# A change to a kernel

A Trainium2 kernel in Tile. Each change is traced through the code before it is run; then its result is given, and at the end why.

## The inputs

From the reference program:

~~~python
D_MODEL = 1024
BATCH = 1
SEQ = 512
DEPTH = 2
DEC_BATCH = 8
DEC_SEQ = 4
PAST_LEN = 1024
PAGE_SIZE = 128
N_A_LAYERS = DEPTH // 2
N_B_LAYERS = DEPTH - N_A_LAYERS
SSM_INNER = 2 * D_MODEL
SSM_HEAD_DIM = 64
SSM_HEADS = SSM_INNER // SSM_HEAD_DIM
SSM_GROUPS = 4
SSM_HEADS_PER_GROUP = SSM_HEADS // SSM_GROUPS
SSM_STATE = 128
CONV_WIDTH = 4
CONV_DIM = SSM_INNER + 2 * SSM_GROUPS * SSM_STATE
SSM_CHUNK = 128
SSM_IN_DIM = SSM_INNER + CONV_DIM + SSM_HEADS
ATT_HEAD_DIM = 128
KV_HEADS = D_MODEL // ATT_HEAD_DIM
WINDOWS = (128, 512, 2048)
DILATIONS = (1, 4, 16)
N_DIL_GROUPS = len(WINDOWS)
Q_HEADS = N_DIL_GROUPS * KV_HEADS
Q_WIDTH = Q_HEADS * ATT_HEAD_DIM
ATT_WIDTH = KV_HEADS * ATT_HEAD_DIM
B_IN_DIM = Q_WIDTH + ATT_WIDTH
WINDOW_MAX = max(WINDOWS)
N_BUCKETS = 32
MAX_DISTANCE = WINDOW_MAX
NORM_EPS = 1e-5
NEG_INF = -1e30
kernel_name = "yoco_ssd_dilated_window_step"
_drawn_inputs = setup_inputs
def setup_inputs(seed: int = 0) -> dict:
    key = jax.random.key(seed)
    ks = jax.random.split(key, 24)
    nrm = jax.random.normal
    f32 = jnp.float32
    n_old = min(WINDOW_MAX, PAST_LEN)
    dt0 = jnp.exp(jax.random.uniform(ks[0], (N_A_LAYERS, SSM_HEADS), f32)
                  * (math.log(0.1) - math.log(0.001)) + math.log(0.001))
    return {
        "x_prompt": nrm(ks[1], (BATCH, SEQ, D_MODEL), f32),
        "x_sample": nrm(ks[2], (DEC_BATCH, DEC_SEQ, D_MODEL), f32),
        "state_ssm": 0.5 * nrm(ks[3], (N_A_LAYERS, DEC_BATCH, SSM_HEADS, SSM_HEAD_DIM, SSM_STATE), f32),
        "state_conv": nrm(ks[4], (N_A_LAYERS, DEC_BATCH, CONV_WIDTH - 1, CONV_DIM), f32),
        "cache_kv": nrm(ks[5], (DEC_BATCH, n_old, 2, KV_HEADS, ATT_HEAD_DIM), f32),
        "a_norm": 1.0 + 0.02 * nrm(ks[6], (N_A_LAYERS, D_MODEL), f32),
        "a_w_in": nrm(ks[7], (N_A_LAYERS, D_MODEL, SSM_IN_DIM), f32) * D_MODEL ** -0.5,
        "a_conv_w": nrm(ks[8], (N_A_LAYERS, CONV_WIDTH, CONV_DIM), f32) * CONV_WIDTH ** -0.5,
        "a_conv_b": 0.02 * nrm(ks[9], (N_A_LAYERS, CONV_DIM), f32),
        "a_dt_bias": dt0 + jnp.log(-jnp.expm1(-dt0)),
        "a_A_log": jnp.log(jax.random.uniform(ks[10], (N_A_LAYERS, SSM_HEADS), f32, 1.0, 16.0)),
        "a_D": 1.0 + 0.02 * nrm(ks[11], (N_A_LAYERS, SSM_HEADS), f32),
        "a_gate_norm": 1.0 + 0.02 * nrm(ks[12], (N_A_LAYERS, SSM_INNER), f32),
        "a_w_out": nrm(ks[13], (N_A_LAYERS, SSM_INNER, D_MODEL), f32) * SSM_INNER ** -0.5,
        "rel_bias": 0.5 * nrm(ks[14], (N_BUCKETS, Q_HEADS), f32),
        "kv_norm": 1.0 + 0.02 * nrm(ks[15], (D_MODEL,), f32),
        "w_kv": nrm(ks[16], (D_MODEL, 2 * ATT_WIDTH), f32) * D_MODEL ** -0.5,
        "b_norm": 1.0 + 0.02 * nrm(ks[17], (N_B_LAYERS, D_MODEL), f32),
        "b_w_in": nrm(ks[18], (N_B_LAYERS, D_MODEL, B_IN_DIM), f32) * D_MODEL ** -0.5,
        "b_w_out": nrm(ks[19], (N_B_LAYERS, ATT_WIDTH, D_MODEL), f32) * ATT_WIDTH ** -0.5,
        "final_norm": 1.0 + 0.02 * nrm(ks[20], (D_MODEL,), f32),
    }
def setup_inputs(seed=0):
    import zlib
    import numpy as np
    out = dict(_drawn_inputs(seed))
    spreads = {}
    factors = {'a_D': 5.432, 'a_gate_norm': 4.046, 'kv_norm': 2.857, 'b_norm': 8.0, 'final_norm': 2.95}
    for name, (base, spread) in spreads.items():
        noise = np.random.default_rng([zlib.crc32(name.encode()), seed]).standard_normal(out[name].shape)
        drawn = base * np.exp(spread * noise) if base else spread * noise
        out[name] = __import__('jax').numpy.asarray(drawn.astype(out[name].dtype))
    for name, factor in factors.items():
        out[name] = (out[name] * factor).astype(out[name].dtype)
    return out
~~~

## The kernel

This version passes the check below. Parts that the changes do not touch are left out, as marked.

~~~python
import math
from contextlib import ExitStack
import numpy as np
import concourse.bacc as bacc
import concourse.bass as bass
import concourse.tile as tile
from concourse import mybir
from concourse._compat import with_exitstack
from concourse.masks import make_identity
F32 = mybir.dt.float32
F32R = mybir.dt.float32r
AF = mybir.ActivationFunctionType
ALU = mybir.AluOpType
AX = mybir.AxisListType
D = 1024
SEQ = 512
NB = 8
TS = 4
T = SEQ + NB * TS
HA = 256
HB = T - HA
KD = D // 128
NH = 32
HP = 64
NG = 4
NST = 128
# ... lines 27 to 29 left out
ATH = 8
PAST = 1024
NU = 640
# ... lines 33 to 36 left out
EPS = 1e-5
NEG = -1e30
SLAB = 13
Z_AT = {1: range(2, 4), 2: range(4, 6), 3: range(6, 16)}
IN_ORDER = []
for _g in range(4):
    IN_ORDER += [("x", 16 + _g), ("x", 20 + _g)] + [("x", 4 * _g + _i) for _i in range(4)]
    if _g == 0:
        IN_ORDER[3:3] = [("z", 0), ("z", 1)]
    IN_ORDER += [("z", _i) for _i in Z_AT.get(_g, ())]
OCN, SKIP = 2, 1
# ... lines 48 to 54 stand in the diff
    large = 16 + (np.log(nf / np.float32(16.0)) / np.float32(math.log(2048 / 16)) * np.float32(16.0)).astype(np.int32)
    return np.where(n < 16, n, np.minimum(large, 31))
def _one_hot(dist, valid):
    oh = np.zeros((33, dist.size), np.float32)
    d = np.where(valid, dist, 0).reshape(-1)
    v = valid.reshape(-1)
    col = np.arange(d.size)
    oh[_bucket(d)[v], col[v]] = 1.0
    oh[32, col[~v]] = 1.0
    return oh
def _union():
    low = np.arange(512)
    return np.concatenate([low[low % 16 < TS], np.arange(512, PAST)])
def _bias_one_hots():
    r = np.arange(4)[:, None, None, None]
    pb = np.arange(2)[None, :, None, None]
# ... lines 71 to 81 left out
    for dil, nw in ((1, 128), (4, 128), (16, 128)):
        for t in range(TS):
            dd = PAST + t - pos
            smp.append(_one_hot(dd, (dd >= 0) & (dd % dil == 0) & (dd // dil <= nw)))
    return np.concatenate(parts, 1), np.stack(smp, 1)
def _consts():
# ... lines 88 to 99 left out
    hl = np.zeros((128, 6), np.float32)
    for c, lo in ((0, (row >= 8) & (row < 12)), (2, (row >= 4) & (row < 8)), (4, np.arange(128) >= 33)):
        hl[:, c] = lo
        hl[:, c + 1] = 1 - 2 * lo
    cst = np.concatenate([tri, sm.reshape(128, 16), sel.reshape(128, 16), hl], 1)
    return np.ascontiguousarray(cst), seg
@with_exitstack
def tile_yoco_step(
    ctx: ExitStack,
    tc: tile.TileContext,
    xT, w_in, w_dt, w_out, wkv, wb, wo, gains, convp, dconst, dskip, sconv, s0, ck, cv,
    rel, ohp, ohs, cst, seg,
    yT, kvT, convT, ssmP, ssmS,
):
    nc = tc.nc
    dma = nc.sync.dma_start
# ... lines 116 to 120 left out
    def mm(*a, **k):
        pin(nc.tensor.matmul(*a, **k))
# ... lines 123 to 125 left out
    slab = ctx.enter_context(tc.tile_pool(name="slab", bufs=SLAB))
    wpool = ctx.enter_context(tc.tile_pool(name="wpool", bufs=2))
    psum = ctx.enter_context(tc.tile_pool(name="psum", bufs=1, space=bass.MemoryType.PSUM))
    dram = ctx.enter_context(tc.tile_pool(name="dram", bufs=1, space=bass.MemoryType.DRAM))
    def half(name, dt=F32, shape=(128, 4, T)):
        return slab.tile(list(shape), dt, name=name, tag="s")
    def pj(name, cols=512):
        return psum.tile([128, cols], F32, name=name, tag="pj", bufs=3)
    def pss(name, shape=(128, 512)):
        return psum.tile(list(shape), F32, name=name, tag="ss", bufs=5)
    def f32(ap):
        return ap.bitcast(F32)
# ... lines 138 to 142 left out
    g_a, g_gate, g_kv, g_b, g_f = gn[:, 0:8], gn[:, 8:24], gn[:, 24:32], gn[:, 32:40], gn[:, 40:48]
# ... lines 144 to 158 left out
    def fetch_w(src):
        raw = wpool.tile([128, 8, 128], F32, name="wraw", bufs=3)
        dma(raw, src)
        return raw
    def split_w(raw, both=None, lo_eng=nc.vector, fixed=False):
        if both is None:
            hi = wpool.tile([128, 8, 128], F32R, name="whi", bufs=2)
            lo = wpool.tile([128, 8, 128], F32R, name="wlo", bufs=2)
        else:
            hi, lo = both[:, 0], both[:, 1]
        a = nc.scalar.activation(hi, raw, AF.Copy)
        b = lo_eng.tensor_tensor(lo, raw, f32(hi), op=ALU.subtract)
# ... lines 171 to 173 left out
        return hi, lo
    def load_w(src, both=None, lo_eng=nc.vector):
        raw = fetch_w(src)
        with tc.high_priority():
            return split_w(raw, both, lo_eng)
    def hi_lo_rows(out, src, c, rows=128):
        nc.scalar.activation(out, src, AF.Copy, scale=hls[0:rows, c + 1:c + 2])
        nc.vector.scalar_tensor_tensor(out, src, hls[0:rows, c:c + 1], f32(out), op0=ALU.mult, op1=ALU.add)
    def thrice(dst, src):
        nc.gpsimd.tensor_copy(dst[:, :, 0:3 * TS].rearrange("p b (r c) -> p b r c", r=3),
                              src.rearrange("p (b c) -> p b c", c=TS)[:, :, None, :].to_broadcast([128, src.shape[1] // TS, 3, TS]))
    def proj_steps(p, ws, act_h, act_l, c0, c1, k0=0, k1=None):
        n = len(ws) * 8
        o = p[:, 0:c1 - c0]
        for k in range(k0, n if k1 is None else k1):
            hi, lo = ws[k // 8]
            ah, al = act_h[k // 4][:, k % 4, c0:c1], act_l[k // 4][:, k % 4, c0:c1]
            mm(o, hi[:, k % 8, :], ah, start=k == 0, stop=False)
            yield
            mm(o, hi[:, k % 8, :], al, start=False, stop=False)
            yield
            mm(o, lo[:, k % 8, :], ah, start=False, stop=k == n - 1)
            yield
    def full(*a, **k):
        for _ in proj_steps(*a, **k):
            pass
    BLK = (0, 128, 256, 384, T - 128)
    def ms_add(ms, sq, inv, first, last):
        for b, c0 in enumerate(BLK):
            mm(ms[:, b:b + 1], sq[:, c0:c0 + 128], inv, start=first and b == 0, stop=last, skip_group_check=True)
    def rstd_of(ms):
# ... lines 205 to 207 left out
        dgl = half("dg", shape=(128, 4, 136))
# ... lines 209 to 214 left out
        mm(ra.rearrange("p (a b) -> p a b", a=4), ones, dg, start=True, stop=True)
        mm(rb[:, 0:32].rearrange("p (a b) -> p a b", a=4), ones, dl, start=True, stop=True)
        rs = const.tile([128, T], F32, name="rstd", tag="rstd", bufs=2)
        nc.scalar.copy(rs[:, 0:SEQ], ra)
        nc.vector.tensor_copy(rs[:, SEQ:T], rb[:, 0:32])
        return rs
    def rstd_fin(ms, n, b0s, dg, scale=1.0, later=False, keep=lambda ins: ins):
        nb = len(b0s)
        sd = const.tile([128, 5], F32, name="sd", bufs=2)
        keep(nc.scalar.activation(sd[:, 0:nb], ms[:, 0:nb], AF.Sqrt, bias=epst, scale=scale))
        keep(nc.vector.reciprocal(sd[:, 0:nb], sd[:, 0:nb]))
        for b, b0 in enumerate(b0s):
            w = min(128, n - 128 * b)
            keep(nc.vector.tensor_scalar(dg[:, 128 * b:128 * b + w], ident[:, 128 - w:128], sd[:, b:b + 1], None,
                                         op0=ALU.mult))
        def spread():
            rp = pss("rp")
            mm(rp[:, 0:n], ones, dg[:, 0:n], start=True, stop=True)
            return rp
        return spread if later else spread()
    h1d = dram.tile([128, KD, T], F32, name="h1d")
    bvd = dram.tile([8, 32, VN], F32, name="bvd")
    bsd = dram.tile([8, 3, TS, SK], F32, name="bsd")
    aed = dram.tile([2, 128, 128], F32, name="aed")
# ... lines 239 to 244 stand in the diff
    actx = ExitStack()
    wk = actx.enter_context(tc.tile_pool(name="wk_a", bufs=2))
    ac = actx.enter_context(tc.tile_pool(name="ac", bufs=1))
    def tt(name, cols=T):
        return wk.tile([128, cols], F32, name=name, tag="t", bufs=4)
    x_h = [half("xh0", F32R), half("xh1", F32R)]
    x_l = [half("xl0", F32R), half("xl1", F32R)]
    w_raw = [fetch_w(w_in[0])]
    for i in range(2):
        dma(x_t[i][:, :, HA:T], xT[:, 4 * i:4 * i + 4, HA:T])
    w_raw += [fetch_w(w_in[i]) for i in (1, 2)]
    wd = wk.tile([128, 8, 32], F32, name="wd", bufs=1)
    dma(wd, w_dt)
    dcs = ac.tile([128, 2], F32, name="dcs")
    dma(dcs, dconst)
    tm = half("tm").rearrange("p a b -> p (a b)")
    segm = tm[:, 0:136]
    dma(segm, seg)
    cvp = ac.tile([128, NCT, 5], F32, name="cvp")
    dma(cvp, convp)
    scv = ac.tile([128, NCT, NB, 3], F32, name="scv")
    dma(scv, sconv)
    dsk = ac.tile([128, 16], F32, name="dsk")
    dma(dsk, dskip)
    cvo = ac.tile([128, NCT, 27], F32, name="cvo")
    sqx = [half("sqx0"), half("sqx1")]
    def by_row(t, c0):
        return t[:, c0:c0 + NB * TS].rearrange("p (b c) -> p b c", c=TS)
    def conv_in(ti, pa):
        cb = tt("cb", 3 + SEQ + NB * 7)
# ... lines 275 to 277 left out
        nc.scalar.copy(cb[:, 3:3 + HA], pa[:, 0:HA])
        return cb, cs
    def conv_in2(cbs, pb):
        cb, cs = cbs
        nc.scalar.copy(cb[:, 3 + HA:3 + SEQ], pb[:, 0:SEQ - HA])
        nc.scalar.copy(cs[:, :, 3:7], by_row(pb, SEQ - HA))
# ... lines 284 to 288 left out
    def x_sum(i, k, n, first_, last):
        c0, c1 = ((0, HA), (HA, T))[i]
        for kk in range(k, k + n):
            mm(msx[i][:, 0:c1 - c0], ones, part(sqx, kk, c0, c1), start=first_ and kk == k, stop=last and kk == k + n - 1)
    def x_rstd(i):
        c0, c1 = ((0, HA), (HA, T))[i]
        hold(nc.scalar.activation(rs_x[:, c0:c1], msx[i][:, 0:c1 - c0], AF.Sqrt, bias=epst, scale=1.0 / D))
    def x_inv(c0, c1):
        hold(nc.vector.reciprocal(rs_x[:, c0:c1], rs_x[:, c0:c1]))
    def x_mul(k, c0, c1):
        xk = part(x_t, k, c0, c1)
        hold(nc.vector.scalar_tensor_tensor(xk, xk, g_a[:, k:k + 1], rs_x[:, c0:c1], op0=ALU.mult, op1=ALU.mult))
    def x_high(k, c0, c1):
        hold(nc.scalar.activation(part(x_h, k, c0, c1), part(x_t, k, c0, c1), AF.Copy))
    def x_low(k, c0, c1):
        hold(nc.vector.tensor_tensor(part(x_l, k, c0, c1), part(x_t, k, c0, c1), f32(part(x_h, k, c0, c1)), op=ALU.subtract))
    def passes(p, w, c0, c1, high=True, low=True, between=None):
        hi, lo = w
        o = p[:, 0:c1 - c0]
        for k in range(KD if high else 0):
            mm(o, hi[:, k, :], part(x_h, k, c0, c1), start=k == 0, stop=False)
            mm(o, hi[:, k, :], part(x_l, k, c0, c1), start=False, stop=False)
            if between:
                between(k)
        for k in range(KD if low else 0):
            mm(o, lo[:, k, :], part(x_h, k, c0, c1), start=False, stop=k == KD - 1)
    pinned[0] = True
    wps = pss("wps")
    for _ in range(10):
        mm(wps[:, 0:128], ones, ones, start=True, stop=True)
# ... lines 319 to 327 left out
    hi = wpool.tile([128, 8, 128], F32R, name="whi", bufs=2)
    lo = wpool.tile([128, 8, 128], F32R, name="wlo", bufs=2)
# ... lines 330 to 344 left out
    hold(nc.vector.tensor_tensor(lo, w_raw[0], f32(hi), op=ALU.subtract))
# ... lines 346 to 363 left out
        pb = pj("pb")
# ... lines 365 to 374 left out
    def dt_proj():
        dp[0] = pss("dp")
        for k in range(KD):
            for j in range(4):
                xk = x_t[k // 4][:, k % 4, :]
                o = dp[0][32 * j:32 * j + 32]
                mm(o[:, 0:128], wd[:, k, :], xk[:, 128 * j:128 * j + 128], start=k == 0, stop=False, skip_group_check=True)
                mm(o[:, 128:136], wd[:, k, :], xk[:, SEQ + 8 * j:SEQ + 8 * j + 8], start=False, stop=k == KD - 1,
                   skip_group_check=True)
# ... lines 384 to 401 left out
        for c0, n, w in ((0, 1, 128), (128, 2, TS)):
# ... lines 403 to 443 left out
    def conv_out(ti, cbs, out):
# ... lines 445 to 452 left out
        th = cb[:, 0:n]
# ... lines 454 to 473 left out
    def conv_tile(ti, w):
        pa, pb = pj("pa"), pj("pb")
# ... lines 476 to 482 left out
    def z_tile(zi, w):
# ... lines 484 to 486 left out
        th = tt("zth")
        for c0, c1 in ((0, HA), (HA, T)):
# ... lines 489 to 502 left out
    def gate_mul_a(g, i):
        vi, uz = v_t[g][:, i, :], uz_t[g][:, i, :]
        last = g == 3
        (nc.vector if last else nc.gpsimd).tensor_tensor(vi, vi, uz, op=ALU.mult)
# ... lines 507 to 513 left out
    def ssm_chunk(g, c):
# ... lines 515 to 525 left out
        nc.scalar.activation(m_t, m_t, AF.Exp, scale=-1.0)
# ... lines 527 to 532 left out
        bt = wk.tile([128, 128], F32, name="btok")
# ... lines 534 to 573 left out
    def ssm_quad(g, q):
# ... lines 575 to 593 left out
        for jp in range(2):
            s_t.append(wk.tile([128, 2, 512], F32, name="s0", bufs=2))
# ... lines 596 to 600 left out
        bq = bp[:, q].rearrange("p a b -> p (a b)")
# ... lines 602 to 610 left out
        bt = wk.tile([128, 128], F32R, name="btr", bufs=1)
# ... lines 612 to 643 left out
        tmp = wk.tile([128, 4, 4, TS], F32, name="ytmp")
# ... lines 645 to 668 left out
    def filler_a():
        nxt = load_w(w_in[5])
        for i, (kind, t) in enumerate(IN_ORDER):
# ... lines 672 to 674 left out
            if i + 1 < len(IN_ORDER):
                nxt = load_w(w_in[i + 1])
# ... lines 677 to 683 left out
        for _ in range(n):
# ... lines 685 to 690 left out
    th = [ths[:, 0, :], ths[:, 1, :]]
    dt_proj()
    for c0, c1 in ((0, HA), (HA, T)):
# ... lines 694 to 704 left out
    fill = filler_a()
    run((PRO - 5) * 48 + OFF)
    live = []
# ... lines 708 to 731 left out
    wk = bctx.enter_context(tc.tile_pool(name="wk_b", bufs=2))
    h1 = [wk.tile([128, 4, T], F32, name=f"h1_{i}", bufs=1) for i in range(2)]
# ... lines 734 to 740 left out
    def h1_tile(m, pa, pb):
        xk = wk.tile([128, T], F32, name="xk", bufs=2)
# ... lines 743 to 749 left out
        hh, hl = h_h[m // 4][:, m % 4, :], h_l[m // 4][:, m % 4, :]
        nc.scalar.activation(hh, hm, AF.Copy, scale=g_kv[:, m:m + 1])
# ... lines 752 to 760 left out
    def bias_tables():
        rl = wk.tile([66, 384], F32, name="rl", tag="tv", bufs=2)
        relt = wk.tile([66, 384], F32R, name="relt", bufs=1)
        for i in range(2):
            dma(rl[33 * i:33 * i + 33, :], rel.rearrange("p a b -> p (a b)"))
        hi_lo_rows(relt, rl, 4, 66)
        relt = relt.rearrange("p (a b) -> p a b", a=3)
        def hot(t_, src):
            for i in range(2):
                nc.gpsimd.dma_start(t_[33 * i:33 * i + 33], src)
        def fetch(q):
            oh = wk.tile([66, 2 * SK], F32R, name="oh", tag="tb", bufs=2)
            if q < 2:
                oh = oh[:, 0:VN // 2]
                hot(oh, ohp[:, q * (VN // 2):(q + 1) * (VN // 2)])
            elif q < 8:
                oh = oh.rearrange("p (a b) -> p a b", a=2)
                hot(oh, ohs[:, 2 * q - 4:2 * q - 2, :])
            return oh
        nxt = fetch(0)
        yield
        for q in range(8):
            oh, nxt = nxt, fetch(q + 1)
            if q < 2:
                ov = wk.tile([128, VN // 2], F32, name="ov", tag="tv", bufs=2)
                c = 0
                while c < VN // 2:
# ... lines 788 to 791 left out
                    mm(bp_[:, 0:n], relt[:, g, :], oh[:, c:c + n], start=True, stop=True)
                    nc.vector.tensor_copy(ov[:, c:c + n], bp_[:, 0:n])
                    c += n
                    yield
                rows = bvd[:, :, q * (VN // 2):(q + 1) * (VN // 2)].rearrange("h (a r) v -> (h a) r v", r=2)
                dma(rows, ov[:, None, :].to_broadcast([128, 2, VN // 2]))
                continue
            bsr = wk.tile([128, 2, SK], F32, name="bsr", tag="tv", bufs=2)
            g, t = divmod(2 * q - 4, TS)
            for i in range(2):
                b0, b1 = pss("bs0"), pss("bs1")
                mm(b0, relt[:, g, :], oh[:, i, 0:512], start=True, stop=True)
                mm(b1[:, 0:SK - 512], relt[:, g, :], oh[:, i, 512:SK], start=True, stop=True)
                nc.vector.tensor_copy(bsr[:, i, 0:512], b0)
                nc.scalar.copy(bsr[:, i, 512:SK], b1[:, 0:SK - 512])
                yield
            dma(bsd[:, g, t:t + 2, :], bsr.rearrange("(h a) t k -> h a t k", a=16)[:, 0])
    tables = bias_tables()
    nxt = load_out(0)
    prev = None
    for m in range(KD):
        w = nxt
        pa, pb = pj("pa"), pj("pb")
        if m == 0:
            full(pa, w, v_h, v_l, 0, HA, 0, 12)
            full(pb, w, v_h, v_l, HA, T, 0, 12)
            full(pa, w, v_h, v_l, 0, HA, 12, 15)
            full(pb, w, v_h, v_l, HA, T, 12, 15)
            ms_add(ms, ssq, inv_i, True, True)
            full(pa, w, v_h, v_l, 0, HA, 15)
            full(pb, w, v_h, v_l, HA, T, 15)
            nxt = load_out(1)
            prev = pa, pb
            continue
        if m == 1:
            full(pa, w, v_h, v_l, 0, HA, 0, 5)
            rs_v = rstd_of(ms)
            h1_tile(0, *prev)
            full(pa, w, v_h, v_l, 0, HA, 5)
        else:
            full(pa, w, v_h, v_l, 0, HA)
        if m + 1 < KD:
            nxt = load_out(m + 1)
# ... lines 835 to 843 stand in the diff
        nc.vector.tensor_tensor(vt[:, 0:HA], pa[:, 0:HA], rs_h[:, 0:HA], op=ALU.mult)
        nc.vector.tensor_tensor(vt[:, HA:T], pb[:, 0:HB], rs_h[:, HA:T], op=ALU.mult)
        dma(kvT[:, 8 + h, :], vt)
        yield
        vp = pss("vp", (128, 4, 128))
        vsp = pss("vsp")
# ... lines 850 to 869 stand in the diff
    prev = iter(())
    for i, (f, h, wi) in enumerate(order):
        w = [nxt]
        pa, pb = pj("pa"), pj("pb")
        if i == 0:
            full(pa, w, h_h, h_l, 0, HA, 0, 7)
            nxt = load_w(wkv[order[1][2]])
            full(pb, w, h_h, h_l, HA, T, 0, 7)
            full(pa, w, h_h, h_l, 0, HA, 7)
            ms = pss("ms")
            ms_add(ms, hss, inv_d, True, True)
            full(pb, w, h_h, h_l, HA, T, 7)
            prev = pa, pb
            continue
        if i == 1:
            full(pa, w, h_h, h_l, 0, HA, 0, 5)
            rs_h = rstd_of(ms)
            prev = v_out(0, *prev)
            next(prev)
            full(pa, w, h_h, h_l, 0, HA, 5)
        else:
            full(pa, w, h_h, h_l, 0, HA, 0, 5)
            next(prev, 0)
            full(pa, w, h_h, h_l, 0, HA, 5)
        if i + 1 < len(order):
            nxt = load_w(wkv[order[i + 1][2]])
        full(pb, w, h_h, h_l, HA, T, 0, 4)
        next(prev, 0)
        next(tables, 0)
        full(pb, w, h_h, h_l, HA, T, 4)
        if i == 1:
            next(prev, 0)
# ... lines 902 to 984 stand in the diff
            dma(bt[32 * r:32 * r + 32, 0:256].rearrange("p (a c) -> p a c", c=32),
                dap(bvd, h * 32 * VN + r * 8 * 63 + 31, [[VN - 1, 32], [63, 8], [1, 32]]))
            dma(bt[32 * r:32 * r + 32, 256:512].rearrange("p (a c) -> p a c", a=2),
                dap(bvd, h * 32 * VN + V0N + 31, [[VN - 1, 32], [V1N, 2], [1, 128]]))
        return bt
# ... lines 990 to 997 stand in the diff
        g0 = 128 if n == 0 else 256
        sp = pss("sp")
        k0 = max(0, n - 1) * 128
# ... lines 1001 to 1008 stand in the diff
        nc.vector.tensor_tensor_reduce(out=s12, in0=sp[:, g0:g0 + 2 * w].rearrange("p (a c) -> p a c", a=2),
                                       in1=bt12[:, :, 128 - w:128], scale=1.0, scalar=-3e38,
                                       op0=ALU.add, op1=ALU.max, accum_out=mx[:, 1:2])
        nc.vector.tensor_tensor_reduce(out=s_[:, 0:g0], in0=sp[:, 0:g0], in1=bt[:, 256 - g0:256], scale=1.0,
                                       scalar=-3e38, op0=ALU.add, op1=ALU.max, accum_out=mx[:, 0:1])
        nc.vector.tensor_scalar(mx[:, 2:3], mx[:, 0:1], mx[:, 1:2], -1.0, op0=ALU.max, op1=ALU.mult)
        nc.scalar.activation(s_[:, 0:g0 + 2 * w], s_[:, 0:g0 + 2 * w], AF.Exp, bias=mx[:, 2:3], accum_out=mx[:, 3:4])
        nc.vector.tensor_tensor(s12[:, 0, :], s12[:, 0, :], s12[:, 1, :], op=ALU.add)
        nc.vector.reciprocal(mx[:, 3:4], mx[:, 3:4])
        yield
        tp = pss("ptp", (128, 3, 128))
        nk = g0 // 128
        for i in range(nk):
            transpose(tp[:, i, :], s_[:, 128 * i:128 * i + 128], ident)
        transpose(tp[0:w, 2, :], s_[:, g0:g0 + w], ident)
        pt = wk.tile([128, 3, 128], F32, name="pt", bufs=2)
        nc.scalar.copy(pt[:, 0:nk, :], tp[:, 0:nk, :])
        nc.vector.tensor_copy(pt[0:w, 2, :], tp[0:w, 2, :])
        yield
# ... lines 1028 to 1036 stand in the diff
        yield
        transpose(op[:, 128 * n:128 * n + 128], on, ident)
        op_n[h] = op_n.get(h, 0) + 1
# ... lines 1040 to 1062 stand in the diff
        kc = []
        for jp in range(2):
            kc.append(wk.tile([128, 2, NU], F32, name="kc", bufs=2))
            dma(kc[jp], ck[h, q, :, 2 * jp:2 * jp + 2, :])
        for o, c0, c1 in ((s1, 0, 512), (s2, 512, NU), (s2, NU, SK)):
            for j in range(4):
                b = 4 * q + j
                keys = kc[j // 2][:, j % 2, c0:c1] if c1 <= NU else kt[:, SEQ + TS * b:SEQ + TS * b + TS]
                mm(o[32 * j:32 * j + 32, c0 % 512:c0 % 512 + c1 - c0], qs[:, b, :], keys, start=True, stop=True)
        ss = wk.tile([128, SK], F32, name="ss", bufs=1)
        mx = wk.tile([128, 4], F32, name="mxs", bufs=2)
        i16 = 2 * h + q
        nc.vector.tensor_tensor_reduce(out=ss[:, 0:512], in0=s1, in1=sbt[:, 0:512], scale=1.0, scalar=-3e38,
                                       op0=ALU.add, op1=ALU.max, accum_out=mx[:, 0:1])
        nc.vector.tensor_tensor_reduce(out=ss[:, 512:SK], in0=s2[:, 0:SK - 512], in1=sbt[:, 512:SK], scale=1.0,
                                       scalar=-3e38, op0=ALU.add, op1=ALU.max, accum_out=mx[:, 1:2])
# ... lines 1079 to 1083 left out
        for jp in range(2):
            vc.append(wk.tile([128, 2, 5, 128], F32, name="vc", bufs=2))
            dma(vc[jp], cv[h, q, :, 2 * jp:2 * jp + 2, :, :])
        yield
# ... lines 1088 to 1092 left out
        nc.scalar.copy(wt[:, 0:4, :], w1)
        nc.vector.tensor_copy(wt[:, 4, :], w2[:, 0, :])
        nc.vector.tensor_copy(wt[0:TS, 5, :], w2[0:TS, 1, :])
        yield
        so = pss("so")[:, 0:128]
        for i in range(6):
            for j in range(4):
                rows = slice(32 * j, 32 * j + 32)
                if i < 5:
                    mm(so[rows, :], wt[:, i, rows], vc[j // 2][:, j % 2, i, :], start=i == 0, stop=False, skip_group_check=True)
                else:
                    mm(so[rows, :], wt[0:TS, 5, rows], vn[:, j, :], start=False, stop=True, skip_group_check=True)
        nc.scalar.activation(o_s[:, q, h, :], so, AF.Copy, scale=mx[:, 3:4])
    def combine():
        nc.scalar.activation(lsm, lsm, AF.Ln)
        nc.vector.tensor_tensor(lse, lsm, lse, op=ALU.subtract)
        lp = pss("lp")
        transpose(lp[0:16, 0:128], lse, ident)
        ltr = qpad[0][0:16]
# ... lines 1112 to 1120 left out
        for g in range(3):
            nc.vector.tensor_tensor(lgv[:, g], lgv[:, g], mxg, op=ALU.subtract)
        nc.scalar.activation(lt[:, :, 0:12], lt[:, :, 0:12], AF.Exp)
        nc.vector.tensor_reduce(out=sm_, in_=lv, axis=AX.X, op=ALU.add)
# ... lines 1125 to 1128 left out
        yield
# ... lines 1130 to 1135 left out
        yield
        oc = pss("oc", (128, ATH, 2, 16))
        for h in range(ATH):
            for q in range(2):
                mm(oc[:, h, q, :], o_s[:, q, h, :], cm[:, 2 * h + q, :], start=True, stop=True)
                if q:
                    run(OCN)
        nc.scalar.copy(y_s, oc.rearrange("p h q c -> p h (q c)"))
        sample_y()
    def sample_y():
        if len(late_smp) == 1:
            nc.vector.scalar_tensor_tensor(y_s, y_s, 0.5, u_s, op0=ALU.mult, op1=ALU.mult)
# ... lines 1148 to 1167 stand in the diff
        for i in range(2):
            dma(h2[i], h1d[:, 4 * i:4 * i + 4, :])
        e = half("e").rearrange("p a b -> p (a b)")
        accs, tmps = [e[:, HB * i:HB * i + HB] for i in range(2)], [e[:, HB * (2 + i):HB * (3 + i)] for i in range(2)]
        dgs = [e[:, HB * (4 + i):HB * (5 + i)] for i in range(2)]
# ... lines 1173 to 1179 stand in the diff
            ms = pss("ms")
            for s_ in (0, 1):
                for b, b0 in enumerate(b0s):
                    mm(ms[:, b:b + 1], (accs, tmps)[s_][part if s_ == 0 else 1][:, b0:b0 + 128], inv_d,
                       start=s_ == 0 and b == 0, stop=s_ == 1, skip_group_check=True)
            return ms, n, b0s
        def norm_mul(sums, part, c0, c1):
            ms, n, b0s = sums
            rs = rstd_fin(ms, n, b0s, dgs[part])
            for m in range(0, KD, 2):
                hm = h2[m // 4][:, m % 4:m % 4 + 2, c0:c1]
                nc.vector.tensor_tensor(hm, hm, rs[:, None, 0:n].to_broadcast([128, 2, n]), op=ALU.mult)
                dma(yT[:, m:m + 2, c0:c1], hm)
        get(0)
        parts = ((HA, T), (0, HA))
        for part, (c0, c1) in enumerate(parts):
            n = c1 - c0
            acc = accs[part]
            for m in range(KD):
                get(m + 1)
                p = pj("pa")
                yield from proj_steps(p, [wos[m]], y_h, y_l, c0, c1)
                if part and m == 0:
                    sums = norm_sum(0, *parts[0])
                if part and m == 1:
                    norm_mul(sums, 0, *parts[0])
                hm = h2[m // 4][:, m % 4, c0:c1]
                sq = acc if m == 0 else tmps[m % 2]
                nc.vector.tensor_tensor(hm, p[:, 0:n], hm, op=ALU.add)
                nc.scalar.activation(sq[:, 0:n], hm, AF.Square)
                if 0 < m < KD - 1:
                    nc.gpsimd.tensor_tensor(acc[:, 0:n], acc[:, 0:n], sq[:, 0:n], op=ALU.add)
                nc.scalar.activation(hm, hm, AF.Copy, scale=g_f[:, m:m + 1])
        norm_mul(norm_sum(1, *parts[1]), 1, *parts[1])
    ahead = [0]
    def run(n):
        m = min(n, ahead[0]) if n > OCN else 0
        ahead[0] -= m
        for _ in range(n - m):
            if next(fill, 0) == 0:
                return
# ... lines 1221 to 1230 stand in the diff
        if u == len(units) - 3 + SKIP:
            ahead[0] = ATH * OCN
        if i >= 1:
            next(live[i - 1], 0)
        if 0 <= i < len(units):
            next(live[i], 0)
            run(FA)
            next(live[i], 0)
        if u < len(units):
# ... lines 1240 to 1245 stand in the diff
    run(10000)
    bctx.close()
_IN = ("xT", "w_in", "w_dt", "w_out", "wkv", "wb", "wo", "gains", "convp", "dconst", "dskip", "sconv", "s0", "ck", "cv",
       "rel", "ohp", "ohs", "cst", "seg")
_OUT = {
    "yT": (128, KD, T),
    "kvT": (128, 16, T),
    "convT": (128, NCT, 27),
    "ssmP": (128, NH * HP),
    "ssmS": (NG, 128, NB, 512),
}
def _pack(i):
    i = {k: np.asarray(v) for k, v in i.items()}
    def wtiles(w, k):
        n = w.shape[1] // 128
# ... lines 1261 to 1263 left out
    x = np.concatenate([i["x_prompt"].reshape(SEQ, D), i["x_sample"].reshape(NB * TS, D)], 0)
    wa = i["a_w_in"][0]
    order = [t + 16 if k == "x" else t for k, t in IN_ORDER]
    wb = wtiles(i["b_w_in"][0], KD)
    border = [8 * g + h for h in range(ATH) for g in range(3)] + list(range(24, 32))
    cache = i["cache_kv"][:, _union()]
    ck = cache[:, :, 0].reshape(2, 4, NU, ATH, 128).transpose(3, 0, 4, 1, 2)
    cv = cache[:, :, 1].reshape(2, 4, 5, 128, ATH, 128).transpose(4, 0, 3, 1, 2, 5)
# ... lines 1272 to 1275 left out
    out = {
        "xT": x.T.reshape(KD, 128, T).transpose(1, 0, 2),
        "w_in": wtiles(wa[:, :5120], KD)[order],
        "w_dt": wa[:, 5120:].reshape(KD, 128, NH).transpose(1, 0, 2),
        "w_out": wtiles(i["a_w_out"][0], 16),
        "wkv": wtiles(i["w_kv"], KD),
        "wb": wb[border],
        "wo": wtiles(i["b_w_out"][0], KD),
# ... lines 1284 to 1288 left out
        "sconv": i["state_conv"][0].reshape(NB, 3, NCT, 128).transpose(3, 2, 0, 1),
        "s0": i["state_ssm"][0].reshape(NB, NG, 512, NST).transpose(1, 3, 0, 2),
# ... lines 1291 to 1299 left out
def _unpack(r):
    yt = r["yT"].transpose(2, 1, 0).reshape(T, D)
    inv = np.arange(SEQ).reshape(4, 32, 4).transpose(0, 2, 1).reshape(-1)
    yp = np.empty((SEQ, D), np.float32)
    yp[inv] = yt[:SEQ]
    kv = r["kvT"].transpose(2, 1, 0).reshape(T, 2, ATH, 128)
    kvp = np.empty((SEQ, 2, ATH, 128), np.float32)
    kvp[inv] = kv[:SEQ]
    cv = r["convT"].transpose(2, 1, 0).reshape(27, CONV)
    sp = r["ssmP"].reshape(NST, NH, HP).transpose(1, 2, 0)
    ss = r["ssmS"].reshape(NG, NST, NB, 8, HP).transpose(2, 0, 3, 4, 1)
    return (
        yp.reshape(1, SEQ, D),
        np.ascontiguousarray(yt[SEQ:]).reshape(NB, TS, D),
        np.ascontiguousarray(sp).reshape(1, 1, NH, HP, NST),
        np.ascontiguousarray(ss).reshape(1, NB, NH, HP, NST),
        np.ascontiguousarray(cv[:3]).reshape(1, 1, 3, CONV),
        np.ascontiguousarray(cv[3:]).reshape(1, NB, 3, CONV),
        kvp.reshape(1, SEQ, 2, ATH, 128),
# ... lines 1319 to 1330 left out
~~~

## The check

Each version is built for the chip and then run in the instruction-level simulator with its race detector on. The run must end, and the outputs must be finite and agree with the reference within bounds. A version can fail by a data race, a semaphore race, a deadlock, NaN or inf, wrong values, a read of memory that it has not written, or a refusal by the build. The simulator fills memory that was never written with NaN and refuses most reads of bytes that still belong to an earlier tile. Tile gives a tile its slot at its first write; tiles of one tag take their slots in the order in which the code first writes them, while other ready work may be reordered; a deadlock over slots is found when the kernel is built.

## Change 1, to the kernel above

~~~diff
--- before.py
+++ after.py
@@ -48,7 +48,9 @@
 POOL_A = (0, 1, 2, 3)
 POOL_B = (0, 1, 2)
 PRO, OFF, PACE = 9, 8, (57, 62, 64, 44)
-LA, FA, FB = 2, 14, 15
+LA, FA, FB = 2, 12, 12
+TH = T // 2
+PE_ = SEQ - TH
 def _bucket(dist):
     n = np.maximum(dist, 0)
     nf = np.maximum(n, 1).astype(np.float32)
@@ -239,6 +241,7 @@
     sed0 = dram.tile([128, 2, 8], F32, name="sed0")
     sed = dram.tile([2, NH, 32], F32, name="sed")
     vnd = dram.tile([NB, TS, ATH, 128], F32, name="vnd")
+    kvd = dram.tile([ATH, 128, T + SEQ], F32, name="kvd")
     def dap(t, off, ap):
         a = t[:]
         return bass.AP(tensor=a.tensor, offset=a.offset + off, ap=ap)
@@ -835,9 +838,6 @@
         full(pb, w, v_h, v_l, HA, T)
         h1_tile(m, pa, pb)
         next(tables, 0)
-    KT = [half("kt0"), half("kt1")]
-    Vb = [half("vb0", shape=(128, 4, 4, 128)), half("vb1", shape=(128, 4, 4, 128))]
-    Vr = [half("vr0", shape=(128, 4, 4, 128)), half("vr1", shape=(128, 4, 4, 128))]
     vsn = wk.tile([32, ATH, 128], F32, name="vsn", bufs=1)
     def v_out(h, pa, pb):
         vt = wk.tile([128, T], F32, name="vt", tag="vt", bufs=4)
@@ -850,20 +850,16 @@
         for n in range(4):
             transpose(vp[:, n, :], vt[:, 128 * n:128 * n + 128], ident)
         transpose(vsp[0:32, 0:128], vt[:, SEQ:T], ident)
-        nc.scalar.copy(Vb[h // 4][:, :, h % 4, :], vp)
+        vb = wk.tile([128, 4, 128], F32, name="vb", tag="xk", bufs=2)
+        nc.scalar.copy(vb, vp)
+        dma(kvd[h, :, T:T + SEQ], vb.rearrange("p n d -> p (n d)"))
         nc.scalar.copy(vsn[:, h, :], vsp[0:32, 0:128])
-        if h % 4 == 3:
-            moves.extend((h // 4, r, n) for r in range(4) for n in range(4))
-    moves = []
-    def regroup():
-        for i, r, n in moves[0:3]:
-            nc.gpsimd.dma_start(Vr[i][32 * n:32 * n + 32, r], Vb[i][32 * r:32 * r + 32, n])
-        del moves[0:3]
     def k_out(h, pa, pb):
-        kt = KT[h // 4][:, h % 4, :]
+        kt = wk.tile([128, T], F32, name="kt", tag="vt", bufs=4)
         nc.vector.tensor_tensor(kt[:, 0:HA], pa[:, 0:HA], rs_h[:, 0:HA], op=ALU.mult)
         nc.vector.tensor_tensor(kt[:, HA:T], pb[:, 0:HB], rs_h[:, HA:T], op=ALU.mult)
         dma(kvT[:, h, :], kt)
+        dma(kvd[h, :, 0:T], kt)
         yield
     order = [(v_out, h, 8 + h) for h in range(ATH)] + [(k_out, h, h) for h in range(ATH)]
     nxt = load_w(wkv[8])
@@ -902,83 +898,186 @@
         prev = f(h, pa, pb)
         next(prev)
         next(tables, 0)
-        if i > 9:
-            regroup()
-            regroup()
         if i == 8:
             dma(vnd[:].rearrange("b t h d -> (b t) h d"), vsn)
-    b_h, b_l = [half("bh0", F32R)], [half("bl0", F32R)]
-    b_h.append(half("bh1", F32R))
-    b_l.append(half("bl1", F32R))
-    for k in range(KD):
-        tmp = wk.tile([128, T], F32, name="hb", tag="vt", bufs=4)
-        hk = h1[k // 4][:, k % 4, :]
-        hh, hl = b_h[k // 4][:, k % 4, :], b_l[k // 4][:, k % 4, :]
-        nc.vector.scalar_tensor_tensor(tmp, hk, g_b[:, k:k + 1], rs_h, op0=ALU.mult, op1=ALU.mult)
-        nc.scalar.activation(hh, tmp, AF.Copy)
-        nc.vector.tensor_tensor(hl, tmp, f32(hh), op=ALU.subtract)
+    quarters = [half(f"bq{j}", F32R) for j in range(7)]
+    def bq(j, k):
+        return quarters[j][:, k, 0:TH], quarters[j][:, k, TH:T]
+    for k in range(4):
+        b1, b2 = (wk.tile([128, T], F32, name="hb", tag="vt", bufs=4) for _ in range(2))
+        for t_, kk in ((b1, k), (b2, k + 4)):
+            nc.vector.scalar_tensor_tensor(t_, h1[kk // 4][:, kk % 4, :], g_b[:, kk:kk + 1], rs_h, op0=ALU.mult, op1=ALU.mult)
+        ts_ = wk.tile([128, 4, TH], F32, name="bt", tag="tb", bufs=2)
+        b11, b12, b21, b22 = b1[:, 0:TH], b1[:, TH:T], b2[:, 0:TH], b2[:, TH:T]
+        s1, s2, s3, s4 = (ts_[:, j, :] for j in range(4))
+        nc.vector.tensor_tensor(s1, b12, b11, op=ALU.subtract)
+        nc.vector.tensor_tensor(s2, b22, s1, op=ALU.subtract)
+        nc.vector.tensor_tensor(s3, b22, b12, op=ALU.subtract)
+        nc.vector.tensor_tensor(s4, s2, b21, op=ALU.subtract)
+        for j, src in enumerate((b11, s2, b21, s3, s1, s4, b22)):
+            hh, hl = bq(j, k)
+            nc.scalar.activation(hh, src, AF.Copy)
+            nc.vector.tensor_tensor(hl, src, f32(hh), op=ALU.subtract)
     for i in range(2):
         dma(h1d[:, 4 * i:4 * i + 4, :], h1[i])
     bctx.close()
     bctx = ExitStack()
     wk = bctx.enter_context(tc.tile_pool(name="wk_d", bufs=2))
     y_t = [half("y0"), half("y1")]
+    y_l = [t_.bitcast(F32R) for t_ in y_t]
+    y_h = [None, None]
     o_s = half("os", shape=(128, 2, ATH, 128))
+    sums_ = half("sums").rearrange("p a b -> p (a b)")
     lse = wk.tile([128, 16], F32, name="lse", bufs=1)
     lsm = wk.tile([128, 16], F32, name="lsm", bufs=1)
     u_s = wk.tile([128, ATH, NB * TS], F32, name="us", bufs=1)
     y_s = wk.tile([128, ATH, NB * TS], F32, name="ys", bufs=1)
-    qpad = [wk.tile([128, NB, 32], F32, name=f"qpad{i}", bufs=1) for i in range(2)]
+    qpad = [wk.tile([128, NB, 32], F32, name=f"qpad{i}", bufs=1) for i in range(3)]
     sbt = wk.tile([128, SK], F32, name="sbt", bufs=1)
     for t_ in qpad + [sbt]:
         nc.gpsimd.memset(t_, 0.0)
     scale = 1.0 / math.sqrt(128.0)
-    qp_t = {}
-    y_h, y_l = [None, None], [None, None]
-    def q_proj(h, g, w):
-        if g == 0:
-            qp_t[h] = wk.tile([128, 3, SEQ], F32, name="qp", bufs=2)
-        qp, qs = qp_t[h], qpad[h % 2]
-        pa, pb = pj("pa"), pj("pb")
-        yield from proj_steps(pa, [w], b_h, b_l, 0, HA)
-        nc.scalar.activation(qp[:, g, 0:HA], pa[:, 0:HA], AF.Copy, scale=scale)
-        yield from proj_steps(pb, [w], b_h, b_l, HA, T)
-        nc.scalar.activation(qp[:, g, HA:SEQ], pb[:, 0:SEQ - HA], AF.Copy, scale=scale)
-        nc.scalar.activation(qs[:, :, TS * g:TS * g + TS], pb[:, SEQ - HA:HB].rearrange("p (b t) -> p b t", t=TS),
-                             AF.Copy, scale=scale)
-    def gate_proj(h, w):
-        u = y_t[1][:, 3, 0:SEQ] if h == 7 else wk.tile([128, SEQ], F32, name="u", bufs=1)
-        for c0, c1 in ((HA, T), (0, HA)):
-            p = pj("pa" if c0 == 0 else "pb")
-            yield from proj_steps(p, [w], b_h, b_l, c0, c1)
-            for o, q in ((u[:, c0:min(c1, SEQ)], p[:, 0:HA]), (u_s[:, h, :], p[:, SEQ - HA:HB]))[0:1 if c0 == 0 else 2]:
-                nc.scalar.activation(o, q, AF.Tanh, scale=0.5)
-                nc.vector.scalar_tensor_tensor(o, o, 1.0, q, op0=ALU.add, op1=ALU.mult)
-            if h == 6:
-                assert h in att_done
-                gates[h] = u
-                gate_mul(h, c0, min(c1, SEQ))
-                if c0:
-                    sample_y()
-        if h < 6:
-            gates[h] = u
-            gate_mul(h)
-    def gate_mul(h, c0=0, c1=SEQ):
-        if h not in gates or h not in att_done:
+    qp_t, kv_t = {}, {}
+    def fetch_kv(h):
+        kv_t[h] = kv = half("kv")
+        dma(kv[:, 0, :], kvd[h, :, 0:T])
+        dma(kv[:, 1, 0:SEQ], kvd[h, :, T:T + SEQ])
+        for n in range(4):
+            dma(kv[32 * n:32 * n + 32, 2, 0:SEQ].rearrange("p (r d) -> p r d", r=4),
+                dap(kvd, h * 128 * (T + SEQ) + T + 128 * n, [[T + SEQ, 32], [32 * (T + SEQ), 4], [1, 128]]))
+    def samples(ap):
+        return ap.rearrange("p (b t) -> p b t", t=TS)
+    s2_, s3_, s4_ = (sums_[:, 512 * j:512 * j + 512].rearrange("p (a b) -> p a b", b=128) for j in range(3))
+    u2, u3 = sums_[:, 1536:1536 + TH], sums_[:, 1536 + TH:1536 + 2 * TH]
+    w_hi = [wpool.tile([128, 8, 128], F32R, name="whi", bufs=2) for _ in range(2)]
+    w_lo = [wpool.tile([128, 8, 128], F32R, name="wlo", bufs=2) for _ in range(2)]
+    def q_evac(t, half_, p, other=None, sign=1.0):
+        h, g = t
+        if t not in qp_t:
+            qp_t[t] = wk.tile([128, SEQ], F32, name="qp", bufs=7)
+        n = PE_ if half_ else TH
+        qs = qpad[h % 3][:, :, TS * g:TS * g + TS]
+        for o, c0, c1 in ((qp_t[t][:, TH * half_:TH * half_ + n], 0, n), (qs, n, TH))[0:1 + half_]:
+            src = p[:, c0:c1]
+            if c0:
+                src = samples(src)
+            if other is None:
+                nc.scalar.activation(o, src, AF.Copy, scale=scale)
+                continue
+            add = other[:, c0:c1]
+            nc.vector.scalar_tensor_tensor(o, src, sign * scale, samples(add) if c0 else add, op0=ALU.mult, op1=ALU.add)
+    def gate_evac(t, half_, p, other=None, sign=1.0):
+        h = t[0]
+        if other is None:
+            c = p
+        else:
+            c = wk.tile([128, 512], F32, name="s", bufs=3)[:, 0:TH]
+            nc.vector.scalar_tensor_tensor(c, p, sign, other, op0=ALU.mult, op1=ALU.add)
+        th = wk.tile([128, 512], F32, name="s", bufs=3)[:, 0:TH]
+        nc.scalar.activation(th, c, AF.Tanh, scale=0.5)
+        n = PE_ if half_ else TH
+        yt = y_t[h // 4][:, h % 4, TH * half_:TH * half_ + n]
+        u = yt if h == 7 else th[:, 0:n]
+        nc.vector.scalar_tensor_tensor(u, th[:, 0:n], 1.0, c[:, 0:n], op0=ALU.add, op1=ALU.mult)
+        if half_:
+            nc.vector.scalar_tensor_tensor(u_s[:, h, :], th[:, n:TH], 1.0, c[:, n:TH], op0=ALU.add, op1=ALU.mult)
+        if h == 7:
+            gated.add((7, half_))
             return
-        yt = y_t[h // 4][:, h % 4, c0:c1]
-        nc.vector.scalar_tensor_tensor(yt, yt, 0.5, gates[h][:, c0:c1], op0=ALU.mult, op1=ALU.mult)
-        if h in (3, 4):
-            y_h[h // 4], y_l[h // 4] = half("yh", F32R), half("yl", F32R)
-        for hh in range(0 if h == 3 else h, h + 1 if h > 2 else 0):
-            y_split(hh, c0, c1)
-    gates, att_done = {}, set()
+        assert h in att_done
+        nc.vector.scalar_tensor_tensor(yt, yt, 0.5, u, op0=ALU.mult, op1=ALU.mult)
+        y_split(h, TH * half_, TH * half_ + n)
+    gated, att_done = set(), set()
+    def pair_filler():
+        raws, src = {}, {}
+        def fetch(p):
+            if p < len(pairs):
+                raws[p] = [fetch_w(wb[i]) for i in pairs[p][1]]
+        def sums(p):
+            if p >= len(pairs):
+                return
+            ro, rp = raws.pop(p)
+            with tc.high_priority():
+                nc.vector.tensor_tensor(s3_, ro[:, 0:4], rp[:, 0:4], op=ALU.subtract)
+                nc.vector.tensor_tensor(rp[:, 0:4], rp[:, 0:4], rp[:, 4:8], op=ALU.add)
+                nc.vector.tensor_tensor(s2_, rp[:, 0:4], ro[:, 0:4], op=ALU.subtract)
+                nc.vector.tensor_tensor(s4_, ro[:, 4:8], s2_, op=ALU.subtract)
+            src[p] = (ro[:, 0:4], s2_, ro[:, 4:8], s3_, rp[:, 0:4], rp[:, 4:8], s4_)
+        def place(b):
+            i = b % 4
+            return (t_[i // 2][:, 4 * (i % 2):4 * (i % 2) + 4] for t_ in (w_hi, w_lo))
+        def cast(b):
+            p, j = divmod(b, 7)
+            if p >= len(pairs):
+                return
+            hi, lo = place(b)
+            with tc.high_priority():
+                nc.scalar.activation(hi, src[p][j], AF.Copy)
+                nc.vector.tensor_tensor(lo, src[p][j], f32(hi), op=ALU.subtract)
+        def product(b, j, o, fresh, last):
+            hi, lo = place(b)
+            for k in range(4):
+                ah, al = bq(j, k)
+                mm(o, hi[:, k, :], ah, start=fresh and k == 0, stop=False, skip_group_check=True)
+                yield
+                mm(o, hi[:, k, :], al, start=False, stop=False, skip_group_check=True)
+                yield
+                mm(o, lo[:, k, :], ah, start=False, stop=k == 3, skip_group_check=True)
+                yield
+        fetch(0)
+        sums(0)
+        for b in range(3):
+            cast(b)
+        for p, (evac, _, ta, tb) in enumerate(pairs):
+            sc = scale if evac is q_evac else 1.0
+            last = p == len(pairs) - 1
+            ps = {}
+            for j in range(7):
+                if j == 0:
+                    fetch(p + 1)
+                if j == 4:
+                    sums(p + 1)
+                cast(7 * p + j + 3)
+                key = (0, 1, 0, 2, 3, 4, 3)[j]
+                if key not in ps:
+                    ps[key] = pj("pab"[0:2] if key % 2 == 0 else "pb")[:, 0:TH]
+                o = ps[key]
+                yield from product(7 * p + j, j, o, j not in (2, 6), True)
+                with tc.high_priority():
+                    if j == 0:
+                        nc.scalar.activation(u2, o, AF.Copy, scale=sc)
+                    elif j == 1:
+                        nc.vector.scalar_tensor_tensor(u2, o, sc, u2, op0=ALU.mult, op1=ALU.add)
+                    elif j == 2:
+                        evac(ta, 0, o)
+                    elif j == 3:
+                        nc.vector.scalar_tensor_tensor(u3, o, sc, u2, op0=ALU.mult, op1=ALU.add)
+                    elif j == 4:
+                        evac(tb, 1, o, u3)
+                    elif j == 5:
+                        evac(tb, 0, o, u3, -1.0)
+                    else:
+                        evac(ta, 1, o, u2)
+                if p == len(pairs) - 2 and j == 0:
+                    y_alloc(0)
+                if last and j == 0:
+                    y_alloc(1)
+        sample_y()
     def split2(dh, dl, src):
         nc.scalar.activation(dh, src, AF.Copy)
         nc.vector.tensor_tensor(dl, src, f32(dh), op=ALU.subtract)
+    late_split = []
     def y_split(h, c0, c1):
         i, k = h // 4, h % 4
+        if y_h[i] is None:
+            late_split.append((h, c0, c1))
+            return
         split2(y_h[i][:, k, c0:c1], y_l[i][:, k, c0:c1], y_t[i][:, k, c0:c1])
+    def y_alloc(i):
+        y_h[i] = half("yh", F32R)
+        for a in [a for a in late_split if a[0] // 4 == i]:
+            late_split.remove(a)
+            y_split(*a)
     def bias_tile(h):
         bt = wk.tile([128, 512], F32, name="bt", bufs=2)
         for r in range(4):
@@ -990,8 +1089,10 @@
     def attend(h, n):
         if h not in op_t:
             op_t[h] = pss("op")
-        op, bt, qp = op_t[h], bt_t[h], qp_t[h]
-        kt = KT[h // 4][:, h % 4, :]
+        op, bt, qp = op_t[h], bt_t[h], [qp_t[h, g] for g in range(3)]
+        kv = kv_t[h]
+        kt = kv[:, 0, :]
+        vb, vr = (kv[:, i, 0:SEQ].rearrange("p (n d) -> p n d", n=4) for i in (1, 2))
         ktr = kt[:, 0:SEQ].rearrange("p (n r i) -> p r n i", n=4, r=4)
         bt12 = bt[:, 256:512].rearrange("p (a c) -> p a c", a=2)
         w = 32 * (n + 1)
@@ -1001,8 +1102,8 @@
         for g in range(2):
             for r in range(4):
                 mm(sp[32 * r:32 * r + 32, g0 + w * g:g0 + w * g + w],
-                   qp[:, 1 + g, 128 * n + 32 * r:128 * n + 32 * r + 32], ktr[:, r, 0:n + 1, :], start=True, stop=True)
-        mm(sp[:, 0:g0], qp[:, 0, 128 * n:128 * n + 128], kt[:, k0:128 * n + 128], start=True, stop=True)
+                   qp[1 + g][:, 128 * n + 32 * r:128 * n + 32 * r + 32], ktr[:, r, 0:n + 1, :], start=True, stop=True)
+        mm(sp[:, 0:g0], qp[0][:, 128 * n:128 * n + 128], kt[:, k0:128 * n + 128], start=True, stop=True)
         s_ = wk.tile([128, 512], F32, name="s", bufs=3)
         mx = wk.tile([128, 4], F32, name="mx", bufs=4)
         s12 = s_[:, g0:g0 + 2 * w].rearrange("p (a c) -> p a c", a=2)
@@ -1028,9 +1129,9 @@
         pv = pss("pv")[:, 0:128]
         for i in range(nk):
             b = n - nk + 1 + i
-            mm(pv, pt[:, i, :], Vb[h // 4][:, b, h % 4, :], start=i == 0, stop=False, skip_group_check=True)
+            mm(pv, pt[:, i, :], vb[:, b, :], start=i == 0, stop=False, skip_group_check=True)
         for r in range(4):
-            mm(pv[32 * r:32 * r + 32, :], pt[0:w, 2, 32 * r:32 * r + 32], Vr[h // 4][0:w, r, h % 4, :],
+            mm(pv[32 * r:32 * r + 32, :], pt[0:w, 2, 32 * r:32 * r + 32], vr[0:w, r, :],
                start=False, stop=True, skip_group_check=True)
         on = wk.tile([128, 128], F32, name="on", bufs=1)
         nc.scalar.activation(on, pv, AF.Copy, scale=mx[:, 3:4])
@@ -1040,23 +1141,20 @@
         yt = y_t[h // 4][:, h % 4, :]
         if h == 7 and op_n[h] % 2 == 0:
             c0 = HA if n > 1 else 0
-            late_att.append(c0)
-            if len(late_att) == 1:
-                assert y_h[1] is not None
+            assert len(gated) == 2
             nc.vector.scalar_tensor_tensor(yt[:, c0:c0 + HA], op[:, c0:c0 + HA], 0.5, yt[:, c0:c0 + HA], op0=ALU.mult, op1=ALU.mult)
             y_split(h, c0, c0 + HA)
         elif h < 7 and op_n[h] == 4:
             nc.vector.tensor_copy(yt[:, 0:SEQ], op)
             att_done.add(h)
-            gate_mul(h)
     def sample_bias(h):
         for j in range(4):
             dma(sbt[32 * j:32 * j + 12, :], dap(bsd, h * 12 * SK, [[SK, 12], [1, SK]]))
     def sample(h, q):
         if q == 0:
             sample_bias(h)
-        qs = qpad[h % 2]
-        kt = KT[h // 4][:, h % 4, :]
+        qs = qpad[h % 3]
+        kt = kv_t[h][:, 0, :]
         vn = wk.tile([TS, 4, 128], F32, name="vn", bufs=1)
         dma(vn, dap(vnd, h * 128 + 4 * q * TS * ATH * 128, [[ATH * 128, TS], [TS * ATH * 128, 4], [1, 128]]))
         s1, s2 = pss("s1"), pss("s2")
@@ -1148,20 +1246,14 @@
             for i in range(2):
                 split2(y_h[i][:, :, SEQ:T], y_l[i][:, :, SEQ:T], y_s[:, 4 * i:4 * i + 4, :])
         late_smp.append(1)
-    op_t, op_n, bt_t, late_att, late_smp = {}, {}, {}, [], []
-    tiles = []
-    for h in range(1, ATH):
-        tiles += [(q_proj, (h, g), 3 * h + g) for g in range(3)]
-        if h in (2, 4):
-            tiles.append((gate_proj, (h // 2 - 1,), 23 + h // 2))
-    tiles += [(gate_proj, (h,), 24 + h) for h in (2, 3, 4, 7, 5, 6)]
+    op_t, op_n, bt_t, late_smp = {}, {}, {}, []
+    qs_ = [(h, g) for h in range(ATH) for g in range(3)]
+    pairs = [(q_evac, (3 * qs_[i][0] + qs_[i][1], 3 * qs_[i + 1][0] + qs_[i + 1][1]), qs_[i], qs_[i + 1])
+             for i in range(0, 24, 2)]
+    for at, ga, gb in ((8, 0, 1), (13, 2, 3), (14, 7, 5), (15, 4, 6)):
+        pairs.insert(at, (gate_evac, (24 + ga, 24 + gb), (ga,), (gb,)))
     def filler():
-        nxt = load_w(wb[tiles[0][2]])
-        for i, (f, a, _) in enumerate(tiles):
-            w = nxt
-            if i + 1 < len(tiles):
-                nxt = load_w(wb[tiles[i + 1][2]])
-            yield from f(*a, w)
+        yield from pair_filler()
         yield from out_proj()
     def out_proj():
         h2 = [half("h2"), half("h2")]
@@ -1173,7 +1265,7 @@
         wos = {}
         def get(m):
             if m < KD and m not in wos:
-                wos[m] = load_w(wo[m], None if m < 2 else half("wo", F32R, (128, 2, 8, 128)), nc.gpsimd)
+                wos[m] = load_w(wo[m], half("wo", F32R, (128, 2, 8, 128)), nc.gpsimd)
         def norm_sum(part, c0, c1):
             n = c1 - c0
             b0s = (0, 128, n - 128) if n > 256 else (0, 128)
@@ -1221,10 +1313,11 @@
     units = [(f, (h, i)) for h in range(ATH - 1) for f, i in
              ((attend, 0), (sample, 0), (attend, 1), (attend, 2), (sample, 1), (attend, 3))]
     units += [(attend, (7, 2)), (sample, (7, 0)), (sample, (7, 1)), (attend, (7, 3)), (combine, ()), (attend, (7, 0)), (attend, (7, 1))]
-    for g in range(3):
-        for _ in q_proj(0, g, load_w(wb[g])):
-            pass
     fill = filler()
+    fetch_kv(0)
+    for _ in range(2 * 84):
+        next(fill)
+    fetch_kv(1)
     live = []
     for u in range(len(units) + LA + 1):
         i = u - LA
@@ -1240,6 +1333,8 @@
             f, a = units[u]
             if f is attend and a[0] not in bt_t:
                 bt_t[a[0]] = bias_tile(a[0])
+            if f is attend and a[1] == 2 and 0 < a[0] < ATH - 1:
+                fetch_kv(a[0] + 1)
             live.append(f(*a))
             next(live[u])
         run(FB)
~~~

### Trace

1. Hunks in order.
- FA and FB drop to 12; TH = 272 and PE_ = 240 are new.
- DRAM tile `kvd` [8,128,1056] is added.
- KT, Vb, Vr and `regroup` leave the slab. `vb` uses tag xk, `kt` uses tag vt, and both are stored to `kvd`.
- b_h/b_l (4 slab tiles) become seven `quarters`.
- Phase d gets `y_l` as a bitcast of `y_t`, slab tile `sums`, three qpads, qp with bufs=7, `fetch_kv`, and w_hi/w_lo held from wpool.
- q and gate projections become `pair_filler` over tag pj.
- `y_h` is allocated by `y_alloc`. attend and sample read `kv_t`.
- `get` puts every `wo` in the slab. The prologue runs 168 filler steps.

2. Is the seven-product algebra right? The weights are A11=ro[0:4], A12=ro[4:8], A21=rp[0:4], A22=rp[4:8]. `sums` gives s3=A11-A21, s1=A21+A22 (in place, after s3 has read rp), s2=s1-A11, s4=A12-s2. The activations are s1=B12-B11, s2=B22-s1, s3=B22-B12, s4=s2-B21. Paired by j, the products are A11·B11, S2·T2, A12·B21, S3·T3, S1·T1, A22·T4, S4·B22. Then ta half 0 is P(0)+P(2), tb half 1 is u3+P(4), tb half 0 is u3-P(5), and ta half 1 is u2+P(4)+P(6). All four are the wanted blocks.

3. Does the start flag keep the sums? keys = (0,1,0,2,3,4,3), and `fresh` is false at j=2 and j=6. Key 0's bank keeps its written bits from j=0, and key 1 sits in another bank. The Trainium skill's PSUM page says that `first_mm` clears only its own 2 KiB bank and that `last_mm` has no effect, so j=2 adds onto P(0). With three pj slots, key 3 takes a slot freed at j=2 or earlier. Each vector operation has a single PSUM input, because `other` is u2 or u3 in SBUF.

4. Is every qp written before it is read? Each pair has 84 yields, and an evacuation runs on the next call after its product. After 168 calls the j=6 evacuation of pair 1, which is (0,2) half 1, is pending. attend(0,0) reads only columns 0:128, already written at j=2. `run(FB)` then emits the missing half before sample(0,0) at u=1. For head 7, the last q pair is list entry 12 and ends at step 1092; attend(7,2) comes at u=42, after 1164. No gap there.

5. qp with seven slots: tile k needs k-6 of the tiles before it released. Tile 13 is first written on step 84·6+61 = 565. Tile 6 belongs to head 2, whose last reader attend(2,3) is issued at u=17, after 168+24·16+12 = 564 steps. That is one step of margin, in the right order. Tile 7 is at step 313 against 276; tile 22 is at 1045 against 996. This closes.

6. Python asserts. gate 1 is at step 733, and attention 1 ends by 480. gate 5 is at 1237, and gate 6 at 1321, after attention 6 ends at u=44. `assert len(gated) == 2` is met at the start of u=48: 168+24·46+8 = 1280 steps, with 16 held back by `ahead`, while gate 7's second half is at 1261. It holds.

7. Slab during phase d: 7 quarters, y0, y1, os, sums and two kv make 13 = SLAB. `y_alloc(0)` runs on step 1176+13 = 1189, in FB of u=43. kv6's last reader is the pv product of attend(6,3), issued at u=43 before FB, so a slot is free. `y_alloc(1)` is at step 1273, after quarters[0]'s last product ended at 1272. Both find a slot. kv7 (u=39) takes kv5's slot.

8. `kvd` layout: row p = 32r+i of vb block n goes to column T+128n. `fetch_kv` reads offset T+128n, 32 rows, then r by 32 rows, into partitions 32n. That matches the removed Vr[32n.., r] = Vb[32r.., n]. Destination dim 0 steps partitions and later dims stay in the row. `kt` is written under the same name and columns.

9. Does the slab hold out_proj? Tiles alive to the end of it:
- `y_h` twice, read by `proj_steps(p, [wos[m]], y_h, y_l, c0, c1)` in both parts.
- `y_l`, which is now `t_.bitcast(F32R) for t_ in y_t`, so y0 and y1 stay alive: two more.
- h2 twice, used until `norm_mul` of part 1.
- `e`, holding accs, tmps and dgs: one.
Together these are 7, leaving 13-7 = 6 slots.

10. How many `wo` tiles are needed at once? `if m < KD and m not in wos` loads each once, and part 1 uses the same eight `wos[m]`. Formerly m<2 passed None and used whi/wlo of wpool, so 6 slab tiles + 7 = 13 exactly. Now `half("wo", F32R, (128, 2, 8, 128))` serves all eight: 8+7 = 15. The size, 8192 bytes, fits one 8704-byte slot, but two tiles cannot share a slot.

11. Could an early release rescue it? Quarters, os, sums and kv are already counted as gone. Part 0 by hand: get(0) and get(1) take two slots, and through m=4 wo0..wo5 fill all six. At m=5, get(6) asks for a seventh. The first to be released would be wo0, after part 1's m=0 product. That product writes a pj tile which comes after part 0's m=6 and m=7 tiles of the same tag, and m=6 needs wo6. h2 and e await part 1 too, as do y_h and y_l, whose columns 0:HA are read only there. wo6 waits for wo0's last reader, which waits for wo6. No printed line changes SLAB or drops an entry from `wos`.

12. Remaining places. Private space in wk_d changes by qp 14336-12288, u -2048 and qpad +1024: about 1 KiB more, with the total not formable from the printed lines. `vb` (2048 bytes) fits xk's 2176, and `bt` (4352) fits tb's larger `oh`. The in-place `split2` on y_t reads and writes the same elements, without overlap shift.

13. Weighing: algebra, flags, qp and kv order all close. The slab count of 15 against 13 in out_proj is a circular wait over slots on every schedule, so the build should find it before any simulation. A space refusal from the extra 1 KiB is only possible. The forecast is a slot deadlock.

Verdict before the run: it deadlocks (chance of passing: 6 in 100).

### Result

The version deadlocked.

~~~text
DeadlockException: Deadlock detected!
Tile wo_11672 (needed by I-11675, InstActivation from kernel.py::171) is waiting for a slot of tag 's' of pool 'slab' (bufs=13); all of that tag's slots are held by e_11484, h2_11480, h2_11481, wo_11485, wo_11490, wo_11536, wo_11570, wo_11604, wo_11638, y0_6981, y1_6982, yh_10944, yh_11288.
If the tiles on a line above must be live at the same time, raise bufs= for their tag or give some of them another tag.
  line 1422, in kernel: with tile.TileContext(nc) as tc:
~~~

## Why change 1 failed

Another version passed the same check. Against the failing version:

~~~diff
--- before.py
+++ after.py
@@ -924,8 +924,7 @@
     bctx = ExitStack()
     wk = bctx.enter_context(tc.tile_pool(name="wk_d", bufs=2))
     y_t = [half("y0"), half("y1")]
-    y_l = [t_.bitcast(F32R) for t_ in y_t]
-    y_h = [None, None]
+    y_h, y_l = [None, None], [None, None]
     o_s = half("os", shape=(128, 2, ATH, 128))
     sums_ = half("sums").rearrange("p a b -> p (a b)")
     lse = wk.tile([128, 16], F32, name="lse", bufs=1)
@@ -1058,10 +1057,8 @@
                         evac(tb, 0, o, u3, -1.0)
                     else:
                         evac(ta, 1, o, u2)
-                if p == len(pairs) - 2 and j == 0:
-                    y_alloc(0)
-                if last and j == 0:
-                    y_alloc(1)
+                if last and j in (0, 2):
+                    y_alloc(j // 2)
         sample_y()
     def split2(dh, dl, src):
         nc.scalar.activation(dh, src, AF.Copy)
@@ -1074,7 +1071,7 @@
             return
         split2(y_h[i][:, k, c0:c1], y_l[i][:, k, c0:c1], y_t[i][:, k, c0:c1])
     def y_alloc(i):
-        y_h[i] = half("yh", F32R)
+        y_h[i], y_l[i] = half("yh", F32R), half("yl", F32R)
         for a in [a for a in late_split if a[0] // 4 == i]:
             late_split.remove(a)
             y_split(*a)
@@ -1265,7 +1262,7 @@
         wos = {}
         def get(m):
             if m < KD and m not in wos:
-                wos[m] = load_w(wo[m], half("wo", F32R, (128, 2, 8, 128)), nc.gpsimd)
+                wos[m] = load_w(wo[m], half("wo", F32R, (128, 2, 8, 128)) if m < KD - 2 else None, nc.gpsimd)
         def norm_sum(part, c0, c1):
             n = c1 - c0
             b0s = (0, 128, n - 128) if n > 256 else (0, 128)
~~~

The hunk of change 1 that edits `get` makes it pass `half("wo", F32R, (128, 2, 8, 128))` for every `m`. All eight output-weight tiles then want tag `s`, where `SLAB = 13`. `wos` keeps each tile for part 1, which reads the same `wos[m]`, so none is released in part 0.

Seven other slots are held across out_proj: `e`, two `h2`, two `yh`, and `y0` and `y1`, which stay live because `y_l` is a bitcast view of them. That leaves six. `get(0)` to `get(5)` fill them, and the message lists exactly six `wo` tiles. At m=5, `get(6)` asks for `wo_11672`. A slot opens only after part 1 reads `wo0`. Part 1 comes after part 0's m=6, which needs that tile. Seven plus eight is 15 against 13.

The rule is in the message: all slots of the tag are held. The kernel before the change had the same seven (separate `yl` tiles in place of `y0` and `y1`), and its `None if m < 2` sent two weights to `whi` and `wlo` in `wpool`.

The repair's `if m < KD - 2 else None` sends wo6 and wo7 there: 7+6 = 13, a real cure. By count that hunk alone is enough for the slots (not run). Giving `yl` its own tiles leaves the seven unchanged.

The trace in hindsight. The forecast was right. Steps 9 to 11 decided it: seven lasting tiles, six free slots, and wo6 as the first tile refused, all of which the message's list of thirteen holders confirms. Recounted: steps 564 and 565 for qp tile 13, 1280 against 1261 for the head 7 assert, 1189 and 1273 for the two `y_alloc` calls, and 15 against 13 at the end. Step 12 could not form the space total, which rests on left-out lines. The result does not settle the algebra, start flags or race order of the failing version, since no program existed. The passing version keeps the seven products and that evacuation code, so its pass supports them.

To carry over. When a change moves tiles of a kept list into a shared tag, or turns a buffer into a view that keeps its owner alive, add up every tile of that tag whose last reader comes after the last allocation and compare the sum with `bufs`.
